# A change to a kernel

A Trainium2 kernel in raw Bass. Each change is traced through the code before it is run; then its result is given, and at the end why.

## The inputs

From the reference program:

~~~python
D_MODEL = 2048
BATCH = 1
SEQ = 256
DEPTH = 1
ATTN_HEAD_DIM = 64
D_ATTN = D_MODEL // 2
N_ATTN_HEADS = D_ATTN // ATTN_HEAD_DIM
ROT_DIM = ATTN_HEAD_DIM // 4
ROPE_THETA = 500000.0
DILATED_PATTERNS = ((128, 1), (512, 4), (2048, 16))
ATTN_BLOCK = 128
SSM_HEAD_DIM = 64
D_SSM = D_MODEL // 2
N_SSM_HEADS = D_SSM // SSM_HEAD_DIM
SSM_GROUPS = 4
SSM_STATE = 128
CONV_WIDTH = 4
SSD_CHUNK = 128
D_CONV = D_SSM + 2 * SSM_GROUPS * SSM_STATE
DT_MIN = 1e-3
DT_MAX = 1e-1
D_MIX = D_ATTN + D_SSM
D_IN = 3 * D_ATTN + D_SSM + D_CONV + N_SSM_HEADS
N_MEM = 256
N_CROSS_HEADS = 4
CROSS_HEAD_DIM = 128
D_CROSS = N_CROSS_HEADS * CROSS_HEAD_DIM
D_FF = 4 * D_MODEL
EPS = 1e-6
PLE_DIM = 256
RMS_EPS = 1e-6
N_HEADS = 16
QK_NOPE_DIM = 128
QK_ROPE_DIM = 64
V_HEAD_DIM = 128
QK_HEAD_DIM = QK_NOPE_DIM + QK_ROPE_DIM
Q_LORA_RANK = 768
KV_LORA_RANK = 512
ROPE_THETA_2 = 10000.0
Q_BLOCK = 128
D_RNN = D_MODEL
RNN_BLOCKS = 16
RNN_BLOCK_DIM = D_RNN // RNN_BLOCKS
LRU_C = 8.0
def setup_inputs(seed=0):
    out = dict(first_inputs(seed))
    for name, value in second_inputs(seed + 1).items():
        if name != "x":
            out[name + "_2"] = value
    return out
def setup_inputs(seed=0):
    import zlib
    import numpy as np
    out = dict(_drawn_inputs(seed))
    spreads = {}
    factors = {'g_q': 4.307,
     'g_k': 3.848,
     'g_attn_out': 3.756,
     'conv_b': 3.072,
     'g_ssm_out': 4.007,
     'g_cross': 8.0,
     'g_mem': 8.0,
     'g_cq': 8.0,
     'g_ck': 8.0,
     'g_mlp': 2.855,
     'b_gate_2': 62.296,
     'q_norm_2': 8.0,
     'kv_norm_2': 5.996,
     'conv_b_2': 41.584,
     'b_rg_a_2': 200.0,
     'b_rg_x_2': 64.0,
     'ple_norm_2': 200.0,
     'w_rg_a_2': 64.0,
     'w_rg_x_2': 7.306,
     'lru_lambda_2': 60.336,
     'ffn_norm_2': 8.0,
     'w_peer_q_2': 4.476,
     'peer_subkeys_2': 4.473,
     'peer_u_2': 4.93,
     'peer_v_2': 4.438,
     'p_2': 6.385,
     'w_ple_gate_2': 8.0,
     'w_ple_proj_2': 6.396}
    for name, (base, spread) in spreads.items():
        noise = np.random.default_rng([zlib.crc32(name.encode()), seed]).standard_normal(out[name].shape)
        drawn = base * np.exp(spread * noise) if base else spread * noise
        out[name] = jnp.asarray(drawn.astype(out[name].dtype))
    for name, factor in factors.items():
        out[name] = (out[name] * factor).astype(out[name].dtype)
    return out
~~~

## The kernel

This version passes the check below. Parts that the changes do not touch are left out, as marked.

~~~python
from contextlib import ExitStack
import numpy as np
import concourse.bass as bass
from concourse import mybir
F32 = mybir.dt.float32
U32 = mybir.dt.uint32
I32 = mybir.dt.int32
R32 = mybir.dt.float32r
ALU = mybir.AluOpType
ACT = mybir.ActivationFunctionType
AXX = mybir.AxisListType.X
NEG = -1e30
# ... lines 13 to 15 left out
NRAW = 5
NPAIR = 4
# ... lines 18 to 35 left out
class Queue:
    def __init__(self, sem, chain):
        self.sem, self.chain, self.n, self.ops, self.seen = sem, chain, 0, [], {}
    def wait(self, toks):
        for t in toks:
            if t is None:
                continue
            if isinstance(t, list):
                self.wait(t)
                continue
            sem, v, key = t
            if self.seen.get(key, 0) < v:
                self.seen[key] = v
                self.ops.append((0, sem, v))
    def __call__(self, fn, *toks, inc=True):
        self.wait(toks)
        if self.chain and self.n:
            self.wait([self.tok()])
        self.ops.append((1, fn, inc))
        if inc:
            self.n += 1
        return self.tok()
    def tok(self):
        return (self.sem, self.n, id(self))
    def play(self, eng):
        for kind, a, b in self.ops:
            if kind == 0:
                eng.wait_ge(a, b)
            elif kind == 1:
                ins = a(eng)
                if b:
                    ins.then_inc(self.sem, 1)
# ... lines 68 to 70 left out
class Slot:
    def __init__(self, ap, sem):
        self.ap, self.sem, self.n, self.free = ap, sem, 0, None
        SLOTS.append(self)
    def fill(self, q, fn, *toks):
        q.wait([self.free, *toks])
        self.n += 16
        q.ops.append((2, fn, self.sem))
        return (self.sem, self.n, id(self))
class Bank:
    def __init__(self, ap):
        self.ap, self.free = ap, None
class Ring:
    def __init__(self, items):
        self.items, self.at = items, 0
    def next(self):
        self.at += 1
        return self.items[(self.at - 1) % len(self.items)]
def step(g):
    if g is not None:
        try:
            next(g)
        except StopIteration:
            pass
def drain(g):
    for _ in g:
        pass
def pipeline(gens):
    live = []
    gens = list(gens)
    while gens or live:
        if gens:
            live.append(gens.pop(0))
        for g in list(live):
            try:
                next(g)
# ... lines 107 to 109 left out
def twice(g):
    for _ in g:
        step(g)
        yield
def build(nc, A, out):
    ctx = ExitStack()
    with ctx:
        def sb(name, shape, dt=F32):
            return ctx.enter_context(nc.sbuf_tensor(name, shape, dt))
        def sem(name):
            return ctx.enter_context(nc.semaphore(name))
# ... lines 121 to 126 left out
        with nc.sbuf_tensor("BIG", [128, 20480], F32) as BIG:
            pass
        BIGR = sb("BIGR", [128, 20480], R32)
        RAW = sb("RAW", [128, NRAW, UNIT])
        HL = sb("HL", [128, NPAIR, 2, UNIT], R32)
# ... lines 132 to 134 left out
        TMP = sb("TMP", [128, 2, 1024])
# ... lines 136 to 140 left out
        PS = [ctx.enter_context(nc.psum_tensor(f"ps{i}", [128, 512], F32)) for i in range(8)]
# ... lines 142 to 147 left out
        PE = Queue(sem("s_pe"), False)
        V = Queue(sem("s_v"), True)
        S = Queue(sem("s_a"), True)
        G = Queue(sem("s_g"), True)
        SP = Queue(sem("s_sp"), False)
        raws = Ring([Slot(RAW[:, i, :], sem(f"s_w{i}")) for i in range(NRAW)])
        pairs = Ring([Bank(HL[:, i, :, :]) for i in range(NPAIR)])
        dense_banks = Ring([Bank(PS[i][:, :]) for i in range(3)])
        norm_bank = Bank(PS[3][:, :])
        score_banks = Ring([Bank(PS[4][:, :]), Bank(PS[5][:, :])])
        tr_bank = Bank(PS[6][:, :])
        out_bank = Bank(PS[7][:, :])
        tmp_free = [None, None]
# ... lines 161 to 167 left out
        def mm(o, l, r, start, stop, *toks, inc=False):
            return PE(lambda e: e.matmul(o, l, r, start=start, stop=stop, skip_group_check=True), *toks, inc=inc)
        def tr(o, i, *toks, inc=False):
            k = i.shape[0]
            return PE(lambda e: e.transpose(o, i, con("ident")[0:k, 0:k]), *toks, inc=inc)
        def act(o, i, f, *toks, bias=0.0, scale=1.0, acc=None):
            if acc is not None:
                return S(lambda e: e.activation(o, i, f, bias=bias, scale=scale, accum_out=acc), *toks)
            return S(lambda e: e.activation(o, i, f, bias=bias, scale=scale), *toks)
        def scopy(o, i, *toks):
            return S(lambda e: e.copy(o, i), *toks)
        def ts(o, i, s1, s2, op0, op1, *toks):
            if s2 is None:
                return V(lambda e: e.tensor_scalar(o, i, s1, None, op0), *toks)
            return V(lambda e: e.tensor_scalar(o, i, s1, s2, op0, op1), *toks)
        def tt(o, a, b, op, *toks):
            return V(lambda e: e.tensor_tensor(o, a, b, op), *toks)
# ... lines 185 to 190 left out
        def load(dst, src, name, q=None):
            s = Slot(dst, sem(name))
            return s.fill(q or S, lambda e: e.dma_start(dst, src))
        t_con = load(CON[:, :], A["consts"], "s_con")
        t_vec = load(VEC[:, :], A["vecs"], "s_vec")
        XQ = [Slot(X[:, 4 * i:4 * i + 4, :], sem(f"s_x{i}")) for i in range(4)]
        t_x = [q.fill(S, lambda e, i=i, q=q: e.dma_start(q.ap, A["xT"][:, 4 * i:4 * i + 4, :])) for i, q in enumerate(XQ)]
# ... lines 198 to 204 stand in the diff
            a = scopy(hi, src, toks, war)
            return tt(lo, src, hi.bitcast(F32), ALU.subtract, a)
        class Act:
            def __init__(self, hi, lo):
                self.hi, self.lo, self.tok = hi, lo, [None] * hi.shape[1]
            def cut(self, src, c0, n, toks, war=None):
                t = split(src, self.hi[:, c0:c0 + n, :], self.lo[:, c0:c0 + n, :], toks, war)
                for c in range(c0, c0 + n):
                    self.tok[c] = t
                return t
        def hs_act():
# ... lines 216 to 242 stand in the diff
            return p, t
        def products(o, p, w0, a, k, first, last, *toks, end=False):
            wh, wl = p.ap[:, 0, w0:w0 + 128], p.ap[:, 1, w0:w0 + 128]
            mm(o, wh, a.hi[:, k, :], first, False, a.tok[k], *toks)
            mm(o, wh, a.lo[:, k, :], False, False)
            return mm(o, wl, a.hi[:, k, :], False, last, inc=end)
        def dense(n, K, cw, a, evac, bg=None, parts=1):
            c = 0
            for _ in range(n):
# ... lines 252 to 254 left out
                for u in range(parts):
                    p, t = take(K * cw)
                    for j in range(cw // 128):
                        if u == 0:
                            b = dense_banks.next()
                        x, k0 = (a[u], 0) if isinstance(a, list) else (a, u * K)
                        for k in range(K):
                            last = products(b.ap[:, 0:T], p, k * cw + j * 128, x, k0 + k, u == 0 and k == 0,
                                            u == parts - 1 and k == K - 1, t, b.free, end=(k == K - 1))
# ... lines 264 to 267 left out
                    step(bg)
            return last
        def dense_tok(n, K, cw, a, evac, bg=None, parts=1):
            for c in range(n):
                bs = [dense_banks.next() for _ in range(2)]
                for u in range(parts):
                    p, t = take(K * cw)
                    for i, b in enumerate(bs):
                        o = b.ap[:, 0:cw]
                        for k in range(K):
                            wh, wl = p.ap[:, 0, k * cw:k * cw + cw], p.ap[:, 1, k * cw:k * cw + cw]
                            xh, xl = [x[:, u * K + k, i * 128:i * 128 + 128] for x in (a.hi, a.lo)]
                            end = u == parts - 1 and k == K - 1
                            mm(o, xh, wh, u == 0 and k == 0, False, t, b.free, a.tok[u * K + k])
                            mm(o, xh, wl, False, False)
                            last = mm(o, xl, wh, False, end, inc=(k == K - 1))
# ... lines 284 to 286 left out
                    step(bg)
            return last
        class Squares:
            def __init__(self, nch):
                self.nch, self.n, self.todo = nch, 0, []
            def add(self, src, m, *toks):
                i = tmp_at[0] % 2
                tmp_at[0] += 1
                sq = TMP[:, i, 0:m * T].rearrange("p (c t) -> p c t", t=T)
                a = act(sq, src, ACT.Square, *toks, tmp_free[i])
                self.todo.append((i, sq, m, a))
            def flush(self):
                for i, sq, m, a in self.todo:
                    for k in range(m):
                        self.last = mm(norm_bank.ap[:, 0:T], con("ones"), sq[:, k, :], self.n == 0,
                                       self.n == self.nch - 1, a, norm_bank.free, inc=(k == m - 1))
                        self.n += 1
                    tmp_free[i] = self.last
# ... lines 305 to 313 left out
        def sums(src, nch, toks):
            sq = Squares(nch)
            for c0 in range(0, nch, 4):
                m = min(4, nch - c0)
                sq.add(src[:, c0:c0 + m, :], m, toks if len(toks) < nch else toks[c0:c0 + m])
                yield
                sq.flush()
            return sq
        def rms_steps(src, nch, dst, gain, n, toks, war=None, sq=None, keep=None, d0=0, scale=None):
            R = scale
            if R is None:
                if sq is None:
                    sq = yield from sums(src, nch, toks)
                sq.flush()
# ... lines 328 to 330 left out
                rstd(sq.last, R, n, rs_free[r])
            c0 = 0
            while c0 < nch:
                m = min(1 if c0 == 0 else 3 if c0 == 1 else 4, nch - c0)
                if keep is None:
# ... lines 336 to 338 left out
                for c in range(m):
                    t = stt(buf[:, c, :], src[:, c0 + c, :], gain(c0 + c), R, ALU.mult, ALU.mult, toks,
                            war if i is None else tmp_free[i])
                if scale is None:
                    rs_free[r] = t
                t = dst.cut(buf[:, 0:m, :], d0 + c0, m, t, war)
                if i is not None:
                    tmp_free[i] = t
# ... lines 347 to 351 left out
        def head_rstd(src, nch, per, n, toks, dst):
            rows = nch * per
            name, w = ("sel2", 30) if per == 2 else ("sel1", 3)
            sel = con(name)
            bk = score_banks.next()
            for c0 in range(0, nch, 4):
                i = tmp_at[0] % 2
                tmp_at[0] += 1
                sq = TMP[:, i, :].rearrange("p (c t) -> p c t", t=T)
                a = act(sq, src[:, c0:c0 + 4, :], ACT.Square, toks, tmp_free[i])
                for k in range(4):
                    c = c0 + k
                    p = mm(bk.ap[0:rows, 0:T], sel[:, w - per * c:w - per * c + rows], sq[:, k, :],
                           c == 0, c == nch - 1, a, bk.free, inc=(k == 3))
                tmp_free[i] = p
            a = act(dst, bk.ap[0:rows, 0:T], ACT.Sqrt, p, bias=con("eps")[0:rows, :], scale=1.0 / n)
            bk.free = a
            return recip(dst, dst, a)
        class Normed:
            def __init__(self, gain, war, a=None):
                self.a, self.gain, self.war = a or hs_act(), gain, war
                self.late, self.n, self.todo, self.free = [], 0, [], [list(tmp_free)] * 8
            def add(self, c, tok, m=1):
                for j in range(c, c + m):
                    hi = act(self.a.hi[:, j, :], X[:, j, :], ACT.Identity, tok, self.war, scale=vec(self.gain, j))
                    self.low()
                    self.late.append((j, hi))
                while len(self.todo) > 2 or sum(q[2] for q in self.todo) + m > 8:
                    self.flush()
                s = c % 8
                sq = TMP[:, s // 4, s % 4 * T:(s % 4 + m) * T].rearrange("p (c t) -> p c t", t=T)
                self.todo.append((s, sq, m, act(sq, X[:, c:c + m, :], ACT.Square, tok, self.free[s:s + m])))
            def flush(self):
                s, sq, m, a = self.todo.pop(0)
                for k in range(m):
                    self.n += 1
                    self.last = mm(norm_bank.ap[:, 0:T], con("ones"), sq[:, k, :], self.n == 1, self.n == 16, a,
                                   norm_bank.free, inc=(k == m - 1))
                for k in range(s, s + m):
                    self.free[k] = self.last
            def low(self):
                for c, hi in self.late:
                    self.a.tok[c] = stt(self.a.lo[:, c, :], X[:, c, :], vec(self.gain, c),
                                        self.a.hi[:, c, :].bitcast(F32), ALU.mult, ALU.subtract, hi, self.war)
                self.late = []
            def done(self):
                self.low()
                while self.todo:
                    self.flush()
                tmp_free[0] = tmp_free[1] = self.last
# ... lines 402 to 404 left out
        def scaled(o, ps, *toks):
            return tt(o, ps, RX, ALU.mult, *toks)
        def columns(row, c0):
            for i in range(2):
                p = tr(tr_bank.ap[:, i * 128:i * 128 + 128], row[:, i * 128:i * 128 + 128], V.tok(), tr_bank.free,
                       inc=(i == 1))
            tr_bank.free = vcopy(SM[:, c0:c0 + 2], tr_bank.ap[:, 0:256:128], p)
            return tr_bank.free
        def residual(c, ps, tok):
            xt[c] = tt(X[:, c, :], X[:, c, :], ps, ALU.add, tok)
            xn[0].add(c, xt[c])
            return xt[c]
        def residual_only(c, ps, tok):
            xt[c] = tt(X[:, c, :], X[:, c, :], ps, ALU.add, tok)
            return xt[c]
        xt = [t_x[c // 4] for c in range(16)]
        def softmax_head(P, PT, den, score, scale, mask, causal, vl, o, otok, ahead=2):
            b = score_banks.next()
            t = score(b.ap, b.free)
            if mask is not None:
# ... lines 425 to 432 left out
            else:
                V(lambda e: e.tensor_reduce(den[:, 0:2], b.ap.rearrange("p (a k) -> p a k", a=2), AXX, ALU.max,
                                            negate=True), t)
                m = ts(den[:, 0:2], den[:, 0:2], scale, None, ALU.mult, None)
                for i in range(2):
# ... lines 438 to 448 stand in the diff
                t = tr(tr_bank.ap[:, n * 128:n * 128 + 128], P.ap[:, i * T + k * 128:i * T + k * 128 + 128],
                       v, tr_bank.free, inc=(n == len(blocks) - 1))
            P.free = t
            w = 128 * len(blocks)
            a = scopy(PT.ap[:, 0:w], tr_bank.ap[:, 0:w], t, PT.free)
# ... lines 454 to 457 left out
            mm(ob, vl(0), PT.ap[:, 0:T], True, False, a, out_bank.free, otok)
            if causal:
                t = mm(out_bank.ap[lo:lo + hi, 128:T], vl(1), PT.ap[:, T:T + 128], False, True, inc=True)
            else:
                t = mm(ob, vl(1), PT.ap[:, T:2 * T], False, True, inc=True)
            PT.free = t
            out_bank.free = scopy(o, ob, t)
            yield
        class Buf:
            def __init__(self, ap):
# ... lines 468 to 476 stand in the diff
        QT, KT = chunks(0, 8), chunks(2048, 8)
        QK = chunks(0, 16)
        VT = big(4096, 2048).rearrange("p (i d) -> p i d", i=2)
        Z = chunks(6144, 8)
        XBC = chunks(8192, 16)
        XST = big(12288, 2048).rearrange("p (i d) -> p i d", i=2)
        BT = big(14336, 512)
# ... lines 484 to 489 stand in the diff
                ANG = CS1[:, j, :]
                KK = RS[:, 1, :]
                ts(ANG, POS, con("invf"), None, ALU.mult, None)
                ts(KK, ANG, float(np.float32(1 / (2 * np.pi))), ph, ALU.mult, ALU.add, rs_free[1])
                ts(KK, KK, 12582912.0, None, ALU.add, None)
                yield
                ts(KK, KK, 12582912.0, None, ALU.subtract, None)
# ... lines 497 to 509 left out
        def evac_qk(c, ps, tok):
            qkt[c] = scaled(QK[:, c, :], ps, tok, t_posr[0])
            return qkt[c]
        g_an = angles()
        next(g_an)
# ... lines 515 to 517 left out
        def norm_rope():
# ... lines 519 to 521 left out
            for c in range(16):
                b = score_banks.next()
                for j in range(2):
                    t = mm(b.ap[64 * j:64 * j + 64, 0:T], con("ident")[0:32, 2 * c + j:2 * c + j + 1].to_broadcast([32, 64]),
                           rb, True, True, t_r, b.free, inc=(j == 1))
# ... lines 527 to 531 left out
                b = score_banks.next()
                p = mm(b.ap[:, 0:T], con("rot1"), QK[:, c, :], True, True, t, b.free, inc=True)
                rt = TMP[:, 1, 0:T]
                t = tt(rt, b.ap[:, 0:T], CS1[:, 1, :], ALU.mult, p, t_cs[0], tmp_free[1])
                b.free = t
                tt(QK[:, c, :], QK[:, c, :], CS1[:, 0, :], ALU.mult, p)
                qkr[c] = tt(QK[:, c, :], QK[:, c, :], rt, ALU.add)
# ... lines 539 to 545 stand in the diff
            t_rm[0] = columns(KEEP[:, 0, :], 291)
            yield
        def before():
            yield from norm_rope()
            yield from mem_sums()
# ... lines 551 to 559 left out
        def attn(h):
            c, lo = h // 2, 64 * (h % 2)
            q, k = QK[lo:lo + 64, c, :], QK[lo:lo + 64, 8 + c, :]
            def score(b, free):
                for i in range(2):
                    t = mm(b[:, i * T:i * T + T], q[:, i * 128:i * 128 + 128], k, True, True,
                           qkr[c], qkr[8 + c], free, inc=(i == 1))
                return t
            den = SM[:, 256 + 8 * (h % 4):264 + 8 * (h % 4)]
            yield from softmax_head(AP_[h % 4], APT[0], den, score, 1.0, con("mask"), True,
                                    lambda kt: VT[:, kt, h * 64:h * 64 + 64], q, t_v[0], 3)
            atok[c] = S.tok()
        DT = GT[0:16, :]
        t_dt = [None]
        def evac_dt(c, ps, tok):
            t = tt(DT, ps[0:16, :], RX[0:16, :], ALU.mult, tok)
# ... lines 576 to 582 left out
        def log1p_exp(x, m, y, z, p, tok):
            ts(m, x, 0.0, None, ALU.max, None, tok)
            ts(y, x, -1.0, None, ALU.mult, None)
            t = tt(y, x, y, ALU.min)
# ... lines 587 to 589 left out
            tt(y, y, z, ALU.mult)
            tt(z, y, y, ALU.mult)
# ... lines 592 to 608 left out
        def ssd_pre():
            xx = [TMP[0:16, i, j * T:j * T + T] for i in range(2) for j in range(2)]
            V.wait([tmp_free[0], tmp_free[1]])
            t = log1p_exp(DT, *xx, t_dt[0])
            tmp_free[0] = tmp_free[1] = t
# ... lines 614 to 624 left out
            for src, dst in ((ACS, ACT_), (DT, DTT)):
                for i in range(2):
                    p = tr(tr_bank.ap[:, i * 16:i * 16 + 16], src[:, i * 128:i * 128 + 128], t, tr_bank.free,
                           inc=(i == 1))
# ... lines 629 to 632 left out
        def ssd_b():
            while t_xbc[11] is None:
                yield
            yield
            for g in range(4):
                p = tr(tr_bank.ap[:, g * 128:g * 128 + 128], XBC[:, 8 + g, 0:128], t_xbc[11], tr_bank.free, inc=(g == 3))
            tr_bank.free = t_bt[0] = vcopy(BT, tr_bank.ap[:, :], p)
            yield
        def ssd_x(c0):
            while t_xbc[c0] is None or t_xbc[15] is None:
                yield
            yield
            for i in range(2):
                for c in range(c0, c0 + 4):
                    p = tr(tr_bank.ap[:, (c - c0) * 128:(c - c0) * 128 + 128], XBC[:, c, i * 128:i * 128 + 128],
                           t_xbc[c], tr_bank.free, inc=(c == c0 + 3))
# ... lines 649 to 652 left out
        def ssd_head(h):
            g, c, lo = h // 4, h // 2, 64 * (h % 2)
            Bg, Cg = XBC[:, 8 + g, :], XBC[:, 12 + g, :]
            if h % 4 == 0:
                sb_ = score_banks.next()
                for i in range(2):
                    p = mm(sb_.ap[:, i * 128:i * 128 + 128], Bg[:, i * 128:i * 128 + 128],
                           Cg[:, i * 128:i * 128 + 128], True, True, sb_.free, t_xbc[8 + g], t_xbc[12 + g], inc=(i == 1))
                sb_.free = cbt[0] = tt(CB, sb_.ap[:, 0:T].rearrange("p (i l) -> p i l", i=2),
                                       con("triu").unsqueeze(1).to_broadcast([128, 2, 128]), ALU.mult, p)
            k, ecs = h % 2, ECS[h % 3]
            sb_ = score_banks.next()
            p = mm(sb_.ap[:, 0:T], con("ident")[0:16, h:h + 1].to_broadcast([16, 128]), ACS, True, True,
                   sb_.free, t_acs[0], inc=True)
            E_ = EE[k]
            for i in range(2):
                t = ts(E_[:, i * 128:i * 128 + 128], sb_.ap[:, i * 128:i * 128 + 128], ACT_[:, i, h:h + 1], 0.0,
                       ALU.subtract, ALU.min, p)
# ... lines 671 to 679 left out
            t = tt(ecs.ap, ecs.ap, Cg[:, 128:T], ALU.mult, t_xbc[12 + g])
            yield
            p = mm(tr_bank.ap[:, 0:64], BT[:, g * 128:g * 128 + 128], XW.ap, True, True, t_xw, t_bt[0], tr_bank.free, inc=True)
            XW.free = p
            a = scopy(PV.ap, tr_bank.ap[:, 0:64], p, PV.free)
# ... lines 685 to 688 left out
            mm(ob[:, 0:128], xs[:, 0, :], WW[k].ap[:, 0:128], True, True, t, t_xst[0], out_bank.free)
            mm(ob[:, 128:T], xs[:, 1, :], WW[k].ap[:, 128:T], True, False)
            p = mm(ob[:, 128:T], PV.ap, ecs.ap, False, True, a, inc=True)
# ... lines 692 to 695 left out
            sst[c] = tt(Z[lo:lo + 64, c, :], Z[lo:lo + 64, c, :], y, ALU.mult, t_zs[c])
            yield
        def head_norm(src, toks, g):
# ... lines 699 to 701 left out
            for c in range(4):
                b = score_banks.next()
                t = mm(b.ap[:, 0:T], con("ident")[0:4, c:c + 1].to_broadcast([4, 128]), rb, True, True, t_r, b.free,
                       inc=True)
# ... lines 706 to 710 left out
        def mixers():
            yield from g_nr
            yield from ssd_pre()
            APT[0].free = [tmp_free[0], tmp_free[1]]
            yield from pipeline(attn(h) for h in range(16))
            tmp_free[1] = [tmp_free[1], APT[0].free]
            t_attn[0] = [PE.tok(), S.tok()]
            yield from rms_steps(QT, 8, mxa, lambda c: vec("g_attn", c), 1024, t_attn, t_attn)
            yield from ssd_b()
            yield from ssd_x(0)
            yield from pipeline(ssd_head(h) for h in range(8))
            yield from ssd_x(4)
            while t_memcut[0] is None:
                yield
            yield from pipeline([ssm_norm(0), *(ssd_head(h) for h in range(8, 12)), ssm_norm(1),
                                 *(ssd_head(h) for h in range(12, 16)), ssm_norm(2)])
            yield from ssm_norm(3)
        t_ckn = [None]
        def ssm_norm(g):
            yield from rms_steps(Z[:, 2 * g:2 * g + 2, :], 2, mxs, lambda c: vec("g_ssm", 2 * g + c), 256,
                                 [sst[2 * g + 1]], t_memcut, d0=2 * g)
        g_bg = mixers()
        def evac_z(c, ps, tok):
            t = scaled(Z[:, c, :], ps, tok)
# ... lines 735 to 741 left out
        def conv(dst, ps, w, b, tok):
            t_ps = scaled(CX, ps, tok)
# ... lines 744 to 757 left out
        late = []
        for c in range(17):
            if c < 16:
                late.append(act(mh.hi[:, c, :], MEM[:, c, :], ACT.Identity, t_mem, t_hfree, scale=vec("g_mem", c)))
            if c:
                mh.tok[c - 1] = stt(mh.lo[:, c - 1, :], MEM[:, c - 1, :], vec("g_mem", c - 1),
                                    mh.hi[:, c - 1, :].bitcast(F32), ALU.mult, ALU.subtract, late[c - 1], t_hfree)
        t_memcut[0] = V.tok()
        assert t_attn[0] is not None
        def evac_ck(c, ps, tok):
            ckt[c] = tt(CK[:, c, :], ps, KEEP[:, 0, :], ALU.mult, tok, t_attn[0])
# ... lines 769 to 784 left out
        def evac_cq(c, ps, tok):
            cqt[0] = scaled(CQ[:, c, :], ps, tok)
# ... lines 787 to 793 left out
        def cross(h):
            def score(b, free):
                for i in range(2):
                    t = mm(b[:, i * T:i * T + T], CQ[:, h, i * 128:i * 128 + 128], CK[:, h, :], True, True,
                           t_cqn, t_ckn[0], free, inc=(i == 1))
                return t
            den = SM[:, 256 + 8 * (h % 4):264 + 8 * (h % 4)]
            yield from softmax_head(CP[h % 3], CPT, den, score, 128.0 ** -0.5, None, False,
                                    lambda kt: CV[:, kt, h * 128:h * 128 + 128], CQ[:, h, :], t_cv[0])
            cot[h] = S.tok()
# ... lines 804 to 811 left out
        t_cfree = [PE.tok(), V.tok(), S.tok()]
        def evac_up(c, ps, tok):
            i, buf = tmp()
            t = stt(buf[:, 0, :], ps, 0.0, RX, ALU.max, ALU.mult, tok, tmp_free[i])
            a = act(buf[:, 1, :], buf[:, 0, :], ACT.Square, t)
            tmp_free[i] = hid.cut(buf[:, 1:2, :], c, 1, a, t_cfree)
# ... lines 818 to 829 left out
        t_bfree = PE.tok()
        t_rg = Slot(WRG, sem("s_rg")).fill(SP, lambda e: e.dma_start(WRG, A["w_rg"]), t_bfree)
        TRIG = Slot(CS1[:, :, :], sem("s_trig"))
        t_trig = TRIG.fill(SP, lambda e: e.dma_start(CS1[:, :, :], A["trig2"]), qkr[15])
        MASK = Slot(con("mask"), sem("s_mask"))
        t_mask = MASK.fill(SP, lambda e: e.dma_start(con("mask"), A["mask2"]), atok[7])
# ... lines 836 to 843 left out
        def evac_low(c, ps, tok):
            c2t[c] = scaled(LOW[:, c, :], ps, tok, t_bfree)
# ... lines 846 to 849 left out
        def evac_xr(c, ps, tok):
            V.wait([t_bfree])
# ... lines 852 to 856 left out
        def rglru():
            t_prev = None
            for c0 in range(0, 16, 4):
                while xrt[c0 + 3] is None:
                    yield
                yield
                for j in range(4):
                    c = c0 + j
                    bk = score_banks.next()
                    mm(bk.ap[:, 0:T], WRG[:, c * 128:c * 128 + 128], XR[:, c, :], True, True, t_rg, xrt[c], bk.free)
                    p = mm(bk.ap[:, T:2 * T], WRG[:, 2048 + c * 128:2048 + c * 128 + 128], XR[:, c, :], True, True,
                           inc=True)
# ... lines 869 to 876 stand in the diff
                yield
                sq = TMP[:, 1, :].rearrange("p (c t) -> p c t", t=T)
# ... lines 879 to 888 stand in the diff
                    t_prev = ytk[c0 + j] = V.tok()
                yield
        g_rg = rglru()
        dense(16, 8, 128, hn, evac_xr, g_rg, parts=2)
        ym = [None] * 16
        def evac_yr(c, ps, tok):
            v = scaled(YR[:, c, :], ps, tok, t_bfree)
            if c % 4 == 3:
                while ytk[c] is None:
                    next(g_rg)
                a = act(YR[:, c - 3:c + 1, :], YR[:, c - 3:c + 1, :], ACT.Gelu_apprx_tanh, v)
                t = tt(YR[:, c - 3:c + 1, :], YR[:, c - 3:c + 1, :], XR[:, c - 3:c + 1, :], ALU.mult, a, ytk[c])
# ... lines 901 to 905 left out
        def evac_gate(G_, o):
            def evac(c, ps, tok):
                t = scaled(G_[:, c, :], ps, tok, t_wrg, ym[15])
# ... lines 909 to 918 left out
        def rope2(buf, tok):
            bk = score_banks.next()
            p = mm(bk.ap[:, 0:T], con("rot2"), buf, True, True, tok, bk.free, inc=True)
            rt = TMP[:, 1, 0:T]
            t = tt(rt, bk.ap[:, 0:T], CS1[:, 1, :], ALU.mult, p, tmp_free[1], t_trig)
            bk.free = t
            tt(buf, buf, CS1[:, 0, :], ALU.mult, p)
            t = tt(buf, buf, rt, ALU.add)
            tmp_free[1] = t
# ... lines 928 to 931 left out
        def low_norms():
            yield from rms_steps(C_Q, 6, cqs, lambda c: vec("q_norm", c), 768, [c2t[10]], t_yfree)
            yield from rms_steps(CKV, 4, cks, lambda c: vec("kv_norm", c), 512, [c2t[10]], V.tok())
            t_kr[0] = rope2(KR[:, 0, :], c2t[10])
        xo = [None]
        def evac_yo(c, ps, tok):
            xo[0] = tt(XR[:, c, :], GR[:, c, :], ps, ALU.mult, tok, gtok[16 + c])
# ... lines 939 to 948 left out
        def evac_uq(c, ps, tok):
            if c < 16:
                qt2[c] = scopy(QN[:, c, :], ps, tok, xo[0])
                return qt2[c]
            qt2[c] = scopy(QP[:, c - 16, :], ps, tok, t_yo)
# ... lines 954 to 956 left out
        def evac_k2(c, ps, tok):
            if c % 2 == 0:
                qpt[c // 2] = rope2(QP[:, c // 2, :], qt2[16 + c // 2])
            k2t[c] = scopy(K2[:, c, :], ps, tok, t_yo)
# ... lines 961 to 963 left out
        def evac_v2(i, c0, n, ps, tok):
            v2t[0] = scopy(V2[i][:, c0:c0 + n], ps, tok, t_yo, t_uq)
# ... lines 966 to 971 left out
        def mla(h):
            lo = 64 * (h % 2)
            def score(b, free):
                for i in range(2):
                    mm(b[:, i * T:i * T + T], QN[:, h, i * 128:i * 128 + 128], K2[:, h, :], True, False,
                       qt2[h], k2t[h], free, v2t[0])
                    t = mm(b[:, i * T:i * T + T], QP[lo:lo + 64, h // 2, i * 128:i * 128 + 128],
                           KR[lo:lo + 64, 0, :], False, True, qpt[h // 2], t_kr[0], inc=(i == 1))
                return t
            if h < 3:
                MP[h].free = t_ckfree
                V.wait([t_mask])
            if h == 0:
                MPT.free = tmp_free[0]
            den = SM[:, 256 + 8 * (h % 4):264 + 8 * (h % 4)]
            yield from softmax_head(MP[h % 3], MPT, den, score, 192.0 ** -0.5, con("mask"), True,
                                    lambda kt: V2[kt][:, h * 128:h * 128 + 128], QN[:, h, :], v2t[0])
            mot[h] = S.tok()
        g_ml = pipeline(mla(h) for h in range(16))
        drain(g_ml)
        tmp_free[0] = MPT.free
# ... lines 993 to 998 left out
        def evac_ao(c, ps, tok):
            t = tt(GA_[:, c, :], GA_[:, c, :], ps, ALU.mult, tok, gtok[c])
            tt(XR[:, c, :], XR[:, c, :], GA_[:, c, :], ALU.add)
# ... lines 1002 to 1006 left out
        t_bfree = PE.tok()
        HN = big(0, 4096).rearrange("p (i d) -> p i d", i=2)
        SC = big(4096, 4096).rearrange("p (i c n) -> p i c n", i=2, c=16)
        ACC = HF[:, 1, :].rearrange("p (i d) -> p i d", i=2)
        PQ = chunks(8192, 8)
        SK = big(10240, 2048)
        HK = chunks(14336, 16)
        t_sk = Slot(SK, sem("s_sk")).fill(SP, lambda e: e.dma_start(SK, A["subkeys"]), t_bfree, V.tok())
# ... lines 1015 to 1028 stand in the diff
                    yield
            for i in range(2):
                for c0 in range(0, 16, 4):
                    for c in range(c0, c0 + 4):
                        p = tr(tr_bank.ap[:, (c - c0) * 128:(c - c0) * 128 + 128], HK[:, c, i * 128:i * 128 + 128],
                               tr_bank.free, t_hk, inc=(c == c0 + 3))
                    tr_bank.free = t_hn[i] = scopy(HN[:, i, c0 * 128:c0 * 128 + 512], tr_bank.ap, p, t_mixfree)
                    if c0 % 8:
# ... lines 1037 to 1053 stand in the diff
        TOPI = RT[:, 32:64].bitcast(U32).rearrange("p (c k) -> p c k", k=16)
        TOPF = RT[:, 64:96].rearrange("p (c k) -> p c k", k=16)
        BV, BI, PI = RT[:, 96:112], RT[:, 112:128].bitcast(U32), RT[:, 128:144].bitcast(U32)
        PF, I1, I2 = RT[:, 144:160], RT[:, 160:176], RT[:, 176:192]
        CAND, EQ = RT[:, 256:512], RT[:, 512:768].rearrange("p (k j) -> p k j", j=16)
# ... lines 1059 to 1062 left out
        def top16(vals, v16, i16):
            V(lambda e: e.max(v16[:, 0:8], vals))
            V(lambda e: e.max_index(i16[:, 0:8], v16[:, 0:8], vals))
            yield
            V(lambda e: e.match_replace(vals, v16[:, 0:8], vals, -3e38))
            V(lambda e: e.max(v16[:, 8:16], vals))
# ... lines 1069 to 1077 stand in the diff
            tt(CAND.rearrange("p (a b) -> p a b", a=16), TOPV[:, 0, :].unsqueeze(2).to_broadcast([128, 16, 16]),
               TOPV[:, 1, :].unsqueeze(1).to_broadcast([128, 16, 16]), ALU.add)
            yield
            yield from top16(CAND, BV, BI)
            for half, dst in ((0, I1), (1, I2)):
# ... lines 1083 to 1087 left out
                tt(EQ, con("iota").unsqueeze(1).to_broadcast([128, 16, 16]),
                   PF.unsqueeze(2).to_broadcast([128, 16, 16]), ALU.is_equal)
                yield
                tt(EQ, EQ, TOPF[:, half, :].unsqueeze(1).to_broadcast([128, 16, 16]), ALU.mult)
# ... lines 1092 to 1094 left out
            ts(GA[:, i, 16 * h:16 * h + 16], BV, BV[:, 0:1], None, ALU.subtract, None)
            ext[i][h] = vcopy(EX[:, i, 16 * h:16 * h + 16], I1)
        def gather(table, i, k):
            s = gs.next()
            t = s.fill(G, lambda e, s=s: e.indirect_dma_start(
                out=s.ap, out_offset=None, in_=table,
                in_offset=bass.IndirectOffsetOnAxis(ap=EX[:, i, k:k + 1], axis=0)), ext[i][k // 16])
            return s, t
        def dot(i, k):
            s, t = gather(A["peer_u"], i, k)
            s.free = V(lambda e: e.tensor_tensor_reduce(
                s.ap, s.ap, HN[:, i, :], 1.0, 0.0, ALU.mult, ALU.add, DOT[:, i, k:k + 1]), t, t_hn[i])
        acct = [None, None]
        late = [False]
        def values(i, h, t):
            g, d, den = part(i, h)
            stt(g, g, den[:, 1:2], d, ALU.mult, ALU.mult, t)
            for k in range(16 * h, 16 * h + 16):
                s, t = gather(A["peer_v"], i, k)
                if k == 0:
                    t = ts(ACC[:, i, :], s.ap, GA[:, i, 0:1], None, ALU.mult, None, t, t_hfree)
                else:
                    t = stt(ACC[:, i, :], s.ap, GA[:, i, k:k + 1], ACC[:, i, :], ALU.mult, ALU.add, t)
                s.free = acct[i] = t
                yield
        def part(i, h):
            n = 384 + 2 * (8 * i + h)
            return GA[:, i, 16 * h:16 * h + 16], DOT[:, i, 16 * h:16 * h + 16], SM[:, n:n + 2]
# ... lines 1123 to 1131 stand in the diff
                g, d, den = part(i, h)
                a = act(g, g, ACT.Exp, ext[i][h], acc=den[:, 0:1])
                for k in range(16):
                    dot(i, 16 * h + k)
                    if not late[0] or k % 4:
                        step(routes)
                    yield
                t = act(d, d, ACT.Gelu_apprx_tanh, V.tok())
                while late[0] and ready:
                    for n, _ in enumerate(values(*ready.pop(0))):
                        if n % 2:
                            step(routes)
                        yield
                recip(den[:, 1:2], den[:, 0:1], a)
                ready.append((i, h, t))
            for head in ready:
                yield from values(*head)
# ... lines 1149 to 1157 stand in the diff
        t_hfree = dense(16, 8, 128, hp, evac_pq, beside(), parts=2)
        drain(g_sc)
        t_pqfree = [PE.tok(), S.tok()]
        late[0] = True
        PTF = HF[:, 0, 3072:3584].rearrange("p (c t) -> p c t", t=T)
        PRJ = chunks(8192, 16)
        t_p = Slot(PTF, sem("s_p")).fill(SP, lambda e: e.dma_start(PTF, A["pT"]), t_hfree)
        def evac_pr(c, ps, tok):
            return scopy(PRJ[:, c, :], ps, tok, t_pqfree)
# ... lines 1167 to 1171 left out
        for n, _ in enumerate(g_ex):
# ... lines 1173 to 1175 left out
        for c0 in range(0, 16, 2):
            bk = score_banks.next()
            for c in range(c0, c0 + 2):
                for i in range(2):
                    p = tr(bk.ap[:, (c - c0) * T + i * 128:(c - c0) * T + i * 128 + 128],
                           ACC[:, i, c * 128:c * 128 + 128], bk.free, acct[i], inc=(c == c0 + 1 and i == 1))
            t = tt(X[:, c0:c0 + 2, :], X[:, c0:c0 + 2, :], bk.ap.rearrange("p (c t) -> p c t", t=T), ALU.add, p)
            xt[c0] = xt[c0 + 1] = bk.free = t
            xn[0].add(c0, t, 2)
        hg = xn[0].done()
        def evac_pg(c, ps, tok):
            t = scaled(GT[:, :], ps, tok)
            a = act(GT[:, :], GT[:, :], ACT.Sigmoid, t)
            tt(PRJ[:, c, :], PRJ[:, c, :], GT[:, :], ALU.mult, a)
            xt[c] = tt(X[:, c, :], X[:, c, :], PRJ[:, c, :], ALU.add)
            sq.flush()
            sq.add(X[:, c:c + 1, :], 1, xt[c])
            return t
        sq = Squares(16)
        dense(16, 8, 128, hg, evac_pg, parts=2)
        assert taken[0] == len(STREAM)
        sq.flush()
        a = act(RS[:, 0, :], norm_bank.ap[:, 0:T], ACT.Sqrt, sq.last, rs_free[0], bias=con("eps"), scale=1.0 / 2048)
# ... lines 1199 to 1201 left out
        so = [Slot(None, sem(f"s_out{i}")) for i in range(4)]
        for c in range(16):
            t = stt(OUT[:, c, :], X[:, c, :], vec("final_norm", c), RS[:, 0, :], ALU.mult, ALU.mult, V.tok())
            if c % 4 == 3:
                outs.append(so[c // 4].fill(SP, lambda e, c=c: e.dma_start(out[:, c - 3:c + 1, :],
                                                                          OUT[:, c - 3:c + 1, :]), t))
        SP.wait(outs)
        block = ctx.enter_context(nc.Block())
        @block.sync
        def _(e):
            SP.play(e)
        @block.gpsimd
        def _(e):
            G.play(e)
        @block.scalar
        def _(e):
            S.play(e)
        @block.vector
        def _(e):
            V.play(e)
        @block.tensor
        def _(e):
# ... lines 1224 to 1262 left out
def kernel(**inp):
    import concourse.bacc as _bacc
    from concourse.bass_utils import run_bass_kernel_spmd as _run
# ... lines 1266 to 1285 left out
    ar = {
        "xT": actT(a["x"][0]), "memT": actT(a["mem"][0]), "positions": np.ascontiguousarray(a["positions"][0]),
# ... lines 1288 to 1344 left out
~~~

## The check

Each version is built for the chip and then run in the instruction-level simulator with its race detector on. The run must end, and the outputs must be finite and agree with the reference within bounds. A version can fail by a data race, a semaphore race, a deadlock, NaN or inf, wrong values, a read of memory that it has not written, or a refusal by the build. The simulator fills memory that was never written with NaN and refuses most reads of bytes that still belong to an earlier tile.

## Change 1, to the kernel above

~~~diff
--- before.py
+++ after.py
@@ -198,7 +198,7 @@
         POSI = big(0, T).bitcast(I32)
         t_pos = load(POSI, A["positions"].partition_broadcast(128), "s_pos")
         MEM = chunks(16384, 16)
-        t_mem = load(MEM, A["memT"], "s_mem")
+        MEMQ, t_mem = Slot(MEM, sem("s_mem")), [None]
         for q in (PE, V, S):
             q.wait([t_con, t_vec])
         def split(src, hi, lo, toks, war=None):
@@ -216,27 +216,31 @@
             return Act(*[HS[:, j, :].rearrange("p (c t) -> p c t", t=T) for j in range(2)])
         def bigr(o, n):
             return BIGR[:, o:o + n * T].rearrange("p (c t) -> p c t", t=T)
-        loaded, cut_ = [], []
+        loaded, high, cut_ = [], [], []
         def load_unit():
             if len(loaded) < len(STREAM):
                 u = STREAM[len(loaded)]
                 s = raws.next()
                 n = u.shape[1]
                 loaded.append((s, n, s.fill(SP, lambda e: e.dma_start(s.ap[:, 0:n], u))))
-        def cut_unit():
-            if len(cut_) < len(loaded):
-                s, n, t = loaded[len(cut_)]
-                p = pairs.next()
-                s.free = split(s.ap[:, 0:n], p.ap[:, 0, 0:n], p.ap[:, 1, 0:n], t, p.free)
-                cut_.append((p, n, s.free))
+        def high_unit():
+            s, n, t = loaded[len(high)]
+            p = pairs.next()
+            high.append((s, n, p, scopy(p.ap[:, 0, 0:n], s.ap[:, 0:n], t, p.free)))
+        def low_unit():
+            s, n, p, t = high[len(cut_)]
+            s.free = tt(p.ap[:, 1, 0:n], s.ap[:, 0:n], p.ap[:, 0, 0:n].bitcast(F32), ALU.subtract, t)
+            cut_.append((p, n, s.free))
         taken = [0]
         def take(n):
-            while len(cut_) <= min(taken[0] + NPAIR - 1, len(STREAM) - 1):
-                if len(loaded) == len(cut_):
-                    load_unit()
-                cut_unit()
-            while len(loaded) < min(len(cut_) + NRAW, len(STREAM)):
+            end = len(STREAM)
+            while len(high) < min(taken[0] + NPAIR - 1, end):
+                high_unit()
+            while len(cut_) < min(taken[0] + NPAIR - 1, end):
+                low_unit()
                 load_unit()
+            if len(high) < min(taken[0] + NPAIR, end):
+                high_unit()
             p, m, t = cut_[taken[0]]
             assert m == n, (taken[0], m, n)
             taken[0] += 1
@@ -438,11 +442,12 @@
                     a = act(P.ap[:, i * T:i * T + T], b.ap[:, i * T:i * T + T], ACT.Exp, m, P.free,
                             bias=den[:, i:i + 1], scale=scale, acc=den[:, 2 + i:3 + i])
                 b.free = a
+            yield
             recip(den[:, 4:6], den[:, 2:4], a)
             for i in range(2):
                 n = 128 if causal and i == 0 else T
                 v = ts(P.ap[:, i * T:i * T + n], P.ap[:, i * T:i * T + n], den[:, 4 + i:5 + i], None, ALU.mult, None)
-            for _ in range(ahead):
+            for _ in range(ahead - 1):
                 yield
             blocks = [(0, 0), (1, 0), (1, 1)] if causal else [(0, 0), (1, 0), (0, 1), (1, 1)]
             for n, (i, k) in enumerate(blocks):
@@ -468,9 +473,12 @@
                 self.ap, self.free = ap, None
         STREAM = [A[n][i] for n, c in ORDER for i in range(c)]
         h1 = Normed("g_mix", None)
-        while len(cut_) < NPAIR:
+        for _ in range(NRAW):
             load_unit()
-            cut_unit()
+        for _ in range(2):
+            high_unit()
+            low_unit()
+            load_unit()
         for c in range(0, 16, 4):
             h1.add(c, t_x[c // 4], 4)
         h1 = h1.done()
@@ -484,6 +492,7 @@
         t_posr = [None]
         t_cs = [None]
         def angles():
+            t_mem[0] = MEMQ.fill(S, lambda e: e.dma_start(MEM, A["memT"]))
             POS = GT[:, :]
             t_posr[0] = vcopy(POS, POSI, t_pos)
             for j, ph in enumerate((0.25, 0.0)):
@@ -539,7 +548,7 @@
                 tmp_free[1] = qkr[c]
                 yield
         def mem_sums():
-            sq = yield from sums(MEM, 16, [t_mem])
+            sq = yield from sums(MEM, 16, t_mem)
             rstd(sq.last, KEEP[:, 0, :], 2048)
             yield
             yield
@@ -869,8 +878,8 @@
                     a = act(RA[:, j, :], bk.ap[:, 0:T], ACT.Sigmoid, p, t_prev, bias=vec("b_a", c))
                     a = act(RI[:, j, :], bk.ap[:, T:2 * T], ACT.Sigmoid, p, bias=vec("b_x", c))
                     bk.free = a
+                    yield
                     t = ts(RA[:, j, :], RA[:, j, :], NSP[:, c:c + 1], None, ALU.mult, None, a)
-                    yield
                 t = tt(RI, RI, XR[:, c0:c0 + 4, :], ALU.mult)
                 a = act(RM, RA, ACT.Tanh, t, tmp_free[0], scale=-1.0)
                 a = act(RA, RA, ACT.Exp, t)
@@ -879,10 +888,10 @@
                 tt(sq, RA, RA, ALU.mult, a, tmp_free[1])
                 t = tmp_free[1] = stt(RM, sq, 1.0, RM, ALU.add, ALU.mult)
                 a = act(RM, RM, ACT.Sqrt, t)
+                yield
                 V(lambda e: e.memset(RM[:, :, 0:1], 1.0), a)
                 t = tt(RI, RI, RM, ALU.mult)
                 tmp_free[0] = t
-                yield
                 for j in range(4):
                     V(lambda e, j=j, c=c0 + j: e.tensor_tensor_scan(XR[:, c, :], RA[:, j, :], RI[:, j, :], 0.0,
                                                                    ALU.mult, ALU.add), p)
@@ -1015,14 +1024,14 @@
         hp = xn[0].done()
         t_mixfree = V.tok()
         pqt = [None] * 16
-        sct = [[None] * 4, [None] * 4]
-        t_sc = [None] * 4
+        sct = [[None] * 8, [None] * 8]
+        t_sc = [None] * 8
         t_hn = [None, None]
         def evac_pq(c, ps, tok):
-            pqt[c] = scaled(PQ[:, c % 8, :], ps, tok, t_bfree, t_sc[c // 4 - 2] if c >= 8 else None)
+            pqt[c] = scaled(PQ[:, c % 8, :], ps, tok, t_bfree, t_sc[c // 2 - 4] if c >= 8 else None)
             return pqt[c]
         gs = Ring([Slot(big(12288 + 2048 * i, 2048), sem(f"s_r{i}")) for i in range(4)])
-        def scoring():
+        def rows():
             for c in range(16):
                 t_hk = stt(HK[:, c, :], X[:, c, :], vec("ffn_norm", c), RX, ALU.mult, ALU.mult, t_bfree)
                 if c % 4 == 3:
@@ -1037,17 +1046,20 @@
                         yield
             for s in gs.items:
                 s.free = [p, t_mixfree]
-            for g in range(4):
-                while pqt[4 * g + 3] is None:
+        def scoring():
+            for h in range(8):
+                while pqt[2 * h + 1] is None:
                     yield
+                bk = score_banks.next()
                 for i in range(2):
-                    bk = score_banks.next()
-                    for j in range(4):
-                        c = 4 * g + j
-                        t_sc[g] = mm(bk.ap[:, j * 128:j * 128 + 128], PQ[:, c % 8, i * 128:i * 128 + 128],
-                                     SK[:, c * 128:c * 128 + 128], True, True, pqt[c], t_sk, bk.free, inc=(j == 3))
-                    sct[i][g] = bk.free = scopy(SC[:, i, 4 * g:4 * g + 4, :].rearrange("p c n -> p (c n)"), bk.ap,
-                                                t_sc[g], t_mixfree)
+                    for c in (2 * h, 2 * h + 1):
+                        o = i * 256 + c % 2 * 128
+                        t_sc[h] = mm(bk.ap[:, o:o + 128], PQ[:, c % 8, i * 128:i * 128 + 128],
+                                     SK[:, c * 128:c * 128 + 128], True, True, pqt[c], t_sk, bk.free,
+                                     inc=(i == 1 and c % 2 == 1))
+                bk.free = scopy(SC[:, :, 2 * h:2 * h + 2, :], bk.ap.rearrange("p (i c n) -> p i c n", i=2, c=2),
+                                t_sc[h], t_mixfree)
+                sct[0][h] = sct[1][h] = bk.free
                 yield
         RT = TMP[:, 0, :]
         TOPV = RT[:, 0:32].rearrange("p (c k) -> p c k", k=16)
@@ -1069,9 +1081,9 @@
             V(lambda e: e.max_index(i16[:, 8:16], v16[:, 8:16], vals))
             yield
         def route(i, h):
-            while sct[i][h // 2] is None:
-                yield
-            V.wait([sct[i][h // 2], tmp_free[0]])
+            while sct[i][h] is None:
+                yield
+            V.wait([sct[i][h], tmp_free[0]])
             for half in range(2):
                 yield from top16(SC[:, i, 2 * h + half, :], TOPV[:, half, :], TOPI[:, half, :])
             vcopy(TOPF, TOPI)
@@ -1123,9 +1135,11 @@
         def experts():
             work = [(i, h) for h in range(8) for i in range(2)]
             routes, ready = chain(work), []
+            while t_hn[1] is None:
+                yield
             for i, h in work:
                 while ext[i][h] is None:
-                    if sct[i][h // 2] is None:
+                    if sct[i][h] is None:
                         yield
                     else:
                         step(routes)
@@ -1149,9 +1163,11 @@
         def chain(work):
             for i, h in work:
                 yield from route(i, h)
-        g_sc, g_ex = scoring(), experts()
+        g_row, g_sc, g_ex = rows(), scoring(), experts()
         def beside():
             while True:
+                step(g_row)
+                step(g_row)
                 step(g_sc)
                 step(g_ex)
                 yield
~~~

### Trace

1. Hunks in order.
- a. `t_mem` becomes a one-element list; `MEMQ` is a Slot on `s_mem` over `MEM` (BIG words 16384..20479).
- b. `cut_unit` splits into `high_unit` (ScalarE copy, RAW slot to `HL[:, i, 0]`) and `low_unit` (VectorE subtract into `HL[:, i, 1]`); `take` is reordered. Touches `raws` (5 slots, `s_w0..4`) and `pairs` (4).
- c. `softmax_head`: one `yield` moves ahead of `recip`; `den`, `P`.
- d. Prologue: 5 loads, then twice high, low, load.
- e. `angles` issues the `MEM` DMA on the ScalarE queue.
- f. `mem_sums` passes `t_mem` for `[t_mem]`.
- g. `rglru`: two yields move earlier; `RA`, `RM`, `RI`, TMP.
- h. `sct` and `t_sc` go from 4 to 8 entries; `evac_pq` indexes `c // 2 - 4`; `rows` splits from `scoring`.
- i. `scoring` works per head: one score bank, four matmuls, one copy into `SC`.
- j. `route` and `experts` index `sct[i][h]`; `experts` first spins on `t_hn[1]`.
- k. `beside` steps `g_row` twice, then `g_sc` and `g_ex`.

2. Hunks b and d, RAW slots. The prologue loads units 0..4 into slots 0..4. After high0 and low0, unit 5 loads into slot 0, and `fill` waits on `self.free`, which `low_unit` has just set. Then unit 6 goes to slot 1.
- First `take` (taken 0): high to 3 gives high2; cut to 3 gives low2 and load 7; high to 4 gives high3.
- `take` at taken t: low(t+2), load(t+7) into slot (t+7)%5 = (t+2)%5, high(t+3).
Can a load overwrite a slot still being read? `s.free` is the low token, and low waits on its high token `t`, so both readers are covered. Each slot has one DMA in flight, so counts 16, 32, ... are unambiguous. Near the end `min(..., end)` stops both loops and `load_unit` guards itself; `loaded` stays ahead of `high`, so no index overruns.

3. Hunk b, pairs. high(t+3) takes pair (t+3)%4 = (t-1)%4 and waits on `p.free`, which belongs to unit t-1. The old `take` cut the same unit t+3 at the same point. The lines setting `p.free` (264-267, 284-286) are left out. low(t+3) carries no `p.free` wait but follows high(t+3), which does. The matmuls wait on `t`, the low token, so both halves are written. `cut_[taken[0]]` exists, since cut reaches taken+3. This closes.

4. Hunks a, e, f. Is `t_mem[0]` set before use? `next(g_an)` runs the fill at once, before `mem_sums` or the `MEM` cut is traced. `Queue.wait` recurses into lists, so `t_mem` works in `act(mh.hi..., t_mem, t_hfree)`. In `sums`, `len(toks)` is 1 < 16, so the list is passed whole. The DMA is issued on S after `h1.done()`, with no wait on earlier users of BIG 16384..20479. The printed uses traced earlier are `POSI` at words 0..255 and `h1` in `HS`; no overlap. Later writers of that range, such as `BT` at 14336..14847, lie below it.

5. Hunk c. `recip(den[:, 4:6], den[:, 2:4], a)` still carries `a`. The total number of yields before the transposes is unchanged. `den` rotates by `h % 4`, so head h+4 reuses head h's columns. Head h runs its scores at round h and `recip` plus the `ts` reads at round h+1. Head h+4's VectorE write of `den[:, 0:2]` follows in the chained V queue, after `recip` waited on `a`. Its accumulator write to `den[:, 2:4]` waits on `m`, a later V token. `P.free` is set at round h+ahead as before. `b.free = a` precedes the new yield. No order is lost.

6. Hunk g. First yield: `bk.free` is set, and `a`, `p` are locals; `RA[:, j]` is touched only by this generator. Second yield: it now lies between the ScalarE `Sqrt` on `RM` and `tmp_free[0] = t`. During that gap `tmp_free[0]` is stale. Does foreground code use TMP slot 0 there? `evac_xr` calls `conv`, whose body and the definitions of `RM`, `RI` are left out. The existing yield after the Tanh already has `RM` live with a stale `tmp_free[0]`, so a foreground TMP user would corrupt `RM` there too. `evac_yr` as printed uses no TMP.

7. Hunks h and i. Chunk c ≥ 8 overwrites `PQ[:, c % 8]`, read by head (c-8)//2 = c//2-4: c=8,9 gives 0; c=14,15 gives 3. Is `t_sc[0]` set by c=8? `dense` steps `bg` inside its loops with `parts=2`, at least once per chunk; the placement is partly left out. Head 0 is traced in the first step after chunk 1, head 3 after chunk 7 and before chunk 8's evacuation. `t_sc[h]` ends as the `inc=True` token; the PSUM page of the Trainium skill states that matmuls complete in program order, so it covers all four.
Offsets o = 0, 128, 256, 384 match `(i c n)` with i=2, c=2, n=128 and fill one 512-column bank. Each matmul is `True, True`, so nothing accumulates and cleared bits are harmless. Heads 6 and 7 finish in later steps or in `drain(g_sc)`.

8. New timing of `SK` and `SC`. The matmuls wait on `t_sk` and `pqt[c]`. The `SC` copy waits on `t_mixfree`, a V token taken after `xn[0].done()`. `SC` (4096..8191) overlaps neither `HN` (0..4095) nor `HK` (14336..18431). The strided `SC` output keeps partitions in dim 0, which is legal for ScalarE.

9. Hunks j and k. Gather slots span 12288..20479 and overlap `HK` and the top of nothing else printed (`SK` ends at 12287). Is `s.free = [p, t_mixfree]` set before the first gather? `t_hn[1]` first becomes non-None at i=1, c0=0, where `0 % 8` gives no yield; c0=4 yields. In `beside`, `g_row` steps come in pairs. Yields: 4 in the `HK` loop, then i0c4, i0c12, i1c4, i1c12. Pair 1 and pair 2 cover `HK`. Pair 3 ends at i0c12, with `t_hn[1]` None. Pair 4 passes i1c4 and ends at i1c12, so `t_hn[1]` is the last copy. The closing `for s in gs.items` loop has not run yet; it runs in pair 5.

10. The step of `g_ex` after pair 4. `experts` leaves its spin. `ext[0][0]` is None. Four `beside` steps in, with one step per part (two per chunk), `pqt[1]` is set at step 4 if `evac` precedes `step(bg)`. `step(g_sc)` then sets `sct[0][0]` before `step(g_ex)`. With one step per chunk it was set earlier still. So `step(routes)` runs without yielding until `ext[0][0]` is set, then `dot(0, 0)` gathers into slot 0 with `free` None or stale. Slot 0 is 12288..14335, just below `HK`, and then `yield` follows.

11. What orders that gather? `ext[0][0]`, a V token later than `t_mixfree` in the chained V queue, so the old users are covered. Pair 5 then overwrites `s.free` of slot 0, which `dot` set to the reduce token, with `[p, t_mixfree]`. The fifth gather, `dot(0, 4)`, reuses slot 0 and waits only on `p`, `t_mixfree` and `ext[0][0]`. The reduce reading slot 0 comes after `ext[0][0]` on V. Nothing orders the second DMA after the first DMA or after that read. Both DMAs also share `s_r0`, so the wait for 16 can be met by mixed increments.

12. Weighing. Steps 2-8 close. Step 11 loses a wait, provided `sct[0][0]` is set at `beside` step 4; the `evac` line is left out, but the printed `step(bg)` follows the omitted block, which favours it. If scoring came one step later, the version would pass. The unordered write of the gather into slot 0 is met when the DMA is issued, before its increments make the `s_r0` wait ambiguous. The forecast is a data race, with a semaphore race second.

Verdict before the run: it fails with a data race (chance of passing: 17 in 100).

### Result

The version failed with a data race.

~~~text
RaceCondition: Single-core race (core 0)
WRITE(BIG) without proper synchronization with prior op WRITE(BIG) that updates s_r0 to 16, but this WRITE only waited on s_r0 >= 0. Both are SDMA packets (numbered per (queue, engine) ring, over the whole run, in the order their producers registered them): prior is packets on SWDGE queue 0 (qPoolDynamic) engines 0,1,2,3,4,5,6,7,8,9,10,11,12,13,14,15 (#0 on engine 0); current is packets on SWDGE queue 0 (qPoolDynamic) engines 0,1,2,3,4,5,6,7,8,9,10,11,12,13,14,15 (#4 on engine 0): same ring (engine 0), but no packet from #0 up to (not including) #4 carries DMB or WB, and a bit on the later pac [cut]
Prior Instruction I-1618 :  PL DMACopy out=[dt.float32@BIG_set+12288:[[20480, 128], [1, 2048]]] in=[dt.float32@in_peer_u_set:[[2048, 16384], [1, 2048]], dt.uint32@CS1_set:[[512, 128], [1, 1]], R[Pool_last_index_1616]] queue=qPoolDynamic mode=Copy oob_is_err=True cce_op=AluOpType.bypass single_packet=False ant_dge_precooked=False  update:S[s_r0]+=16
Current Instruction I-1631 :  PL DMACopy out=[dt.float32@BIG_set+12288:[[20480, 128], [1, 2048]]] in=[dt.float32@in_peer_u_set:[[2048, 16384], [1, 2048]], dt.uint32@CS1_set+4:[[512, 128], [1, 1]], R[Pool_last_index_1629]] queue=qPoolDynamic mode=Copy oob_is_err=True cce_op=AluOpType.bypass single_packet=False ant_dge_precooked=False  update:S[s_r0]+=16
~~~

## Trying a fix

Step 11 found it: I-1618 is `dot(0, 0)` and I-1631 is `dot(0, 4)` (index `CS1_set+4`), both writing BIG words from 12288, the second waiting only on `s_r0` >= 0. The message is cut. A repair must finish `rows` before `experts` gathers.

~~~diff
--- before.py
+++ after.py
@@ -1136,5 +1136,5 @@
             work = [(i, h) for h in range(8) for i in range(2)]
             routes, ready = chain(work), []
-            while t_hn[1] is None:
+            while gs.items[0].free is None:
                 yield
             for i, h in work:
~~~

The four `free` values are set together, with no yield between, after the last `HN` copy is traced. The spin now ends only then, so no gather's `free` is overwritten and `dot(0, 4)` waits for the reduce of `dot(0, 0)`. Experts start one `beside` step later, in pair 5; `rows` reaches its end without them, so no endless spin arises. The remaining risk is a later fault hidden by this one, chiefly in the moved `rglru` yields or left-out lines. Chance of passing: 88 in 100.

The patched version passed the check.

The run confirms that `dot(0, 0)` no longer gathers before `rows` has set the four `free` values; the patched version was not run on a chip. The patch cures the fault and keeps the whole split into `rows` and `scoring`. It gives up only the start of `experts` in pass 4, which moves to pass 5. The other hunks passed together with it, and no run tested one alone. The printed code shows no second place to mend. The sentence that a repair must finish `rows` first asks for more than is needed: it is enough that the four assignments are traced before the first gather, or that they keep a newer token.

## Why change 1 failed

The rule comes from the code: `fill` waits only on `self.free` and on the tokens passed to it. A later assignment to `free` therefore loses the order after a use, unless the new value, a passed token or a token that the queue has already waited for is itself ordered after that use. Here neither `[p, t_mixfree]` nor `ext[0][0]` is. Before the change the closing loop stood in `scoring` ahead of every score, so no gather could precede it.

The result could be wrong on a chip too (not run). The Trainium skill, "DMA: Bandwidth & Descriptors", states that a shared queue does not order two DMAs, and that two in flight on one semaphore can meet a wait early. `DOT[:, 0, 0]` could use mixed rows.

The trace in hindsight. Step 11 decided it, on the yield count of step 9. The failing run settles step 10's doubt: `sct[0][0]` was set by pass 4. The mixed increments on `s_r0` that step 11 names have the same cause, and the patched version is free of them.

Step 4 is false in "Later writers of that range ... lie below it": `HK` (14336..18431) and gather slots 2 and 3 (16384..20479) write inside the range of `MEM`. Step 9 is false in "nothing else printed": `XST` (12288..14335), `BT` and `MEM` also lie under the slots, in earlier phases.

Steps 3, 5, 6 and 7 rested on left-out lines; the patched version keeps those hunks and passes the simulator. Step 10 also rested on left-out lines.

To carry over. When one tracing generator is split into several that are stepped in turn, count the yields up to each line that assigns a slot's `free` token. Check that the consumer's release condition turns true only after that assignment, or that the value assigned is ordered after every use already traced, so that no newer token is lost.
